# A change to a kernel

A Trainium2 kernel in raw Bass. Each change is traced through the code before it is run; then its result is given, and at the end why.

## The inputs

From the reference program:

~~~python
D_MODEL = 1024
BATCH = 1
SEQ = 512
DEPTH = 1
RET_HEADS = 4
RET_QK_DIM = 128
RET_V_DIM = 256
RET_CHUNK = 128
RET_QK_WIDTH = RET_HEADS * RET_QK_DIM
RET_V_WIDTH = RET_HEADS * RET_V_DIM
ROPE_BASE = 10000.0
SGU_GROUPS = 4
SGU_GROUP_DIM = 256
SGU_CHUNK = 128
SGU_WIDTH = SGU_GROUPS * SGU_GROUP_DIM
IN_WIDTHS = (RET_QK_WIDTH, RET_QK_WIDTH, RET_V_WIDTH, RET_V_WIDTH, SGU_WIDTH, SGU_WIDTH, D_MODEL, D_MODEL)
IN_WIDTH = 7168
IN_SPLITS = (512, 1024, 2048, 3072, 4096, 5120, 6144)
PEER_HEADS = 8
PEER_N_KEYS = 128
PEER_N_EXPERTS = PEER_N_KEYS * PEER_N_KEYS
PEER_KEY_DIM = 256
PEER_HALF = PEER_KEY_DIM // 2
PEER_TOPK = 16
PEER_TOKEN_BLOCK = 128
N_MOD = 6
EPS = 1e-6
_first_inputs = first_inputs
_narrow_inputs = first_inputs
CHUNK = 64
GDN_HEADS = 4
GDN_DK = 128
GDN_DV = 128
CONV_W = 4
GLA_HEADS = 4
GLA_DK = 64
GLA_DV = 128
GLA_RANK = 16
GLA_NORMALIZER = 16.0
HGRN_HEADS = 4
HGRN_EXPAND = 128
HGRN_DV = 128
LB_FLOOR = 1e-30
N_EXPERTS = 16
N_GROUPS = 4
def setup_inputs(seed=0):
    out = dict(first_inputs(seed))
    for name, value in second_inputs(seed + 1).items():
        if name != "x":
            out[name + "_2"] = value
    for name, value in third_inputs(seed + 2).items():
        if name != "x":
            out[name + "_3"] = value
    return out
def setup_inputs(seed=0):
    import zlib
    import numpy as np
    out = dict(_drawn_inputs(seed))
    spreads = {}
    factors = {}
    for name, (base, spread) in spreads.items():
        noise = np.random.default_rng([zlib.crc32(name.encode()), seed]).standard_normal(out[name].shape)
        drawn = base * np.exp(spread * noise) if base else spread * noise
        out[name] = __import__('jax').numpy.asarray(drawn.astype(out[name].dtype))
    for name, factor in factors.items():
        out[name] = (out[name] * factor).astype(out[name].dtype)
    return out
~~~

## The kernel

This version passes the check below. Parts that the changes do not touch are left out, as marked.

~~~python
from collections import namedtuple
from contextlib import ExitStack, contextmanager
from itertools import count
import numpy as np
import concourse.bass as bass
from concourse import mybir
F32 = mybir.dt.float32
U32 = mybir.dt.uint32
F32R = mybir.dt.float32r
ACT = mybir.ActivationFunctionType
ALU = mybir.AluOpType
AX = mybir.AxisListType
P = 128
SEQ = 512
NT = SEQ // P
D = 1024
KD = D // P
BANK = 512
# ... lines 19 to 28 left out
def stage(nc, name, *signals):
    sems = [nc.alloc_semaphore(f"{name}_{s}") for s in signals]
# ... lines 31 to 39 left out
def buffers(nc, **shapes):
    with ExitStack() as ctx:
        made = []
        for name, shape in shapes.items():
            shape, dtype = (shape, F32) if isinstance(shape, list) else shape
            made.append(place(nc, ctx, f"{name}_{next(NUMBERS)}", shape, dtype))
        yield made
# ... lines 47 to 50 left out
def over(nc, under, name, shape, dtype=F32):
# ... lines 52 to 54 left out
    half = cut.shape[1] // 2
# ... lines 56 to 58 left out
        c, half = divmod(core.loaded, 2)
# ... lines 60 to 69 left out
    first = core.taken
# ... lines 71 to 74 left out
    start, core.splits = core.splits, min(end, 2 * len(core.plan))
# ... lines 76 to 80 left out
def split_piece(nc, core, dve, c, half, cols=PIECE):
# ... lines 82 to 84 left out
        cols = core.plan[c][1][half].shape[1] * core.plan[c][1][half].shape[2]
# ... lines 86 to 93 left out
    cols = core.plan[c][1][half].shape[1] * core.plan[c][1][half].shape[2]
# ... lines 95 to 101 left out
    cols = core.plan[c][1][half].shape[1] * core.plan[c][1][half].shape[2]
# ... lines 103 to 125 left out
    for _ in range(number):
        next(steps, None)
def project(nc, core, name, xT, runs, kt=KD, loads=(), beside=None, aside=None, after=None, deferred=False):
# ... lines 129 to 284 left out
    def __init__(self, signals, tables, pe=None, act=None, dve=None, pool=None, loads=()):
        self.signals, self.tables, self.loads = signals, tables, loads
# ... lines 287 to 289 left out
        self.steps, self.done = part(eng, *sems) if part is not None else iter(()), 0
    def until(self, number):
        advance(self.steps, number - self.done)
        self.done = max(self.done, number)
    def rest(self):
        for _ in self.steps:
# ... lines 296 to 299 left out
    mine = lambda t: (2 * t, 2 * t + 1)
# ... lines 301 to 308 left out
    def copy(act, t, turned, copied):
        for n in mine(t):
            act.wait_ge(turned, n + 1)
            nc.scalar.copy(yT[0][transposed_bank(KD, n)], view(n)).then_inc(copied, 1)
# ... lines 313 to 319 left out
def project_along(nc, core, name, xT, runs, banks, side, kt=KD):
# ... lines 321 to 414 left out
        done = nc.vector.scalar_tensor_tensor(out[:, back:], u[:, 0:SEQ - back], tap(width - 1 - back), out[:, back:], ALU.mult, ALU.add)
# ... lines 416 to 425 left out
    for half in range(groups):
# ... lines 427 to 432 left out
    t, half = divmod(n, nf // 4)
# ... lines 434 to 436 left out
def copy_transposed(nc, core, act, nf, dst, transposed, copied=None):
    for n in range(NT * nf // 4):
        act.wait_ge(transposed, n + 1)
        done = nc.scalar.copy(dst[transposed_bank(nf, n)], transposed_view(core, n))
# ... lines 441 to 444 left out
        at = transposed_bank(nf, n)
        dve.wait_ge(copied, n + 1)
        nc.vector.tensor_tensor(parts[1][at], transposed_view(core, n), parts[0][at].bitcast(F32), ALU.subtract)
def transpose(nc, core, name, src, dst, nf=KD):
# ... lines 449 to 459 left out
def row_stats(nc, core, dve, src, mv, width, groups, first=0):
# ... lines 461 to 474 left out
def inverse_root(nc, core, pool, v, eps, ready, done, number=0):
# ... lines 476 to 479 left out
def norm(nc, core, name, src, dst, dstT, eps, rms, gain, shift, rows=()):
# ... lines 481 to 538 left out
def closing(nc, core, name, src, yT, how, x, h, eps, rms, gain, shift, loads=(), rows=()):
    first = take(core, name, 2)
# ... lines 541 to 718 left out
    rows = mod[:, 0:2, :].rearrange("p a f -> p (a f)")
# ... lines 720 to 817 left out
    signals = ("ada_used", "ada_landed0", "ada_landed1")
    def pool_part(pool, used, *landed):
        for n, (part, k) in enumerate(lines):
            if n >= 2:
                pool.wait_ge(used, n - 1)
            pool.dma_start(ring[:, n % 2, :], ada_lines(d, part, k)).then_inc(landed[n % 2], 16)
    def dve_part(dve, used, *landed):
        for n, (part, k) in enumerate(lines):
            dve.wait_ge(landed[n % 2], 16 * (n // 2 + 1))
            rows = mod[:, 2 * part:2 * part + 2, :].rearrange("p a f -> p (a f)")
            add_lines(nc, dve, rows, ring[:, n % 2, :], c_col[:, k:k + 1]).then_inc(used, 1)
            yield
# ... lines 830 to 834 left out
    H = RET_HEADS
    ra, rb, weights = core.row_b[:, 0:512], core.row_b[:, 512:1024], core.tmp
    decay = rot[:, :, 0:SEQ]
    rows = mod[:, 2:6, :].rearrange("p a f -> p (a f)")
    turned_bank = lambda n: core.ps[:, 4 + n % 2, :]
    loads = [(cosine[:], d["const_cos"]), (sine[:], d["const_sin"])]
    scores = lambda s: (core.ps[:, 0, :], core.ps[:, 1, 0:3 * P], core.ps[:, 2, 0:2 * P], core.ps[:, 1, 3 * P:4 * P])[s]
    turns = ((0, 1), (2, 2), (1, NT), (3, NT))
    out = lambda t: core.ps[:, 4 + t // 2, t % 2 * RET_DV:(t % 2 + 1) * RET_DV]
    signals = ("rotated", "transposed", "moved", "spread", "cleared", "decay_loaded", "scored", "weighted", "summed", "copied")
# ... lines 845 to 900 left out
    def pool_part(pool, loaded, rotated, transposed, moved, spread, cleared, decay_loaded, scored, weighted, summed, copied):
        pool.wait_ge(transposed, 2 * NT)
        pool.dma_start(decay, d["const_ret_decay"]).then_inc(decay_loaded, 16)
        yield
# ... lines 905 to 968 left out
    turn, copy, rest = turning(nc, core, y, yT, (4, 6))
    loads = [(core.row_a[:], d["ret_gn_g"][0, :].partition_broadcast(P)), (core.row_b[:], d["norm2_g"][0, :].partition_broadcast(P))]
    part = lambda g: y[:, g // RET_HEADS, (g % RET_HEADS) * RET_DV:(g % RET_HEADS + 1) * RET_DV]
    def pe_part(pe, loaded, gained, var_ready, root_ready, normed, turned, copied, cleared):
        for t in range(NT):
            pe.wait_ge(normed, t + 1)
            turn(pe, t, turned, cleared)
            yield
    def act_part(act, loaded, gained, var_ready, root_ready, normed, turned, copied, cleared):
        for t in range(NT):
            copy(act, t, turned, copied)
            yield
    def pool_part(pool, loaded, gained, var_ready, root_ready, normed, turned, copied, cleared):
        pool.wait_ge(loaded, 16 * len(loads))
        for t in range(2):
            nc.gpsimd.tensor_tensor(gate[:, t, :], gate[:, t, :], core.row_a[:], ALU.mult).then_inc(gained, 1)
        inverse_root(nc, core, pool, mv[:, :, 1:2], 1e-6, var_ready, root_ready)
        for t in range(2, NT):
            nc.gpsimd.tensor_tensor(gate[:, t, :], gate[:, t, :], core.row_a[:], ALU.mult).then_inc(gained, 1)
        yield
# ... lines 989 to 1013 left out
    turn, copy, rest = turning(nc, core, u, yT, (6, 4))
    loads = [(core.row_a[:], d["sgu_ln_g"][0, :].partition_broadcast(P)), (core.row_b[:], d["sgu_ln_b"][0, :].partition_broadcast(P)),
             (mixer_b[:], d["sgu_b_t"])]
    def pe_part(pe, loaded, masked, mixer_loaded, var_ready, root_ready, normed, mixed, gated, turned, copied, cleared):
        pe.wait_ge(masked, 1)
        for t in range(NT):
            pe.wait_ge(normed, t + 1)
            if t >= 2:
                pe.wait_ge(gated, t - 1)
            for g in range(SGU_GROUPS):
                mm = nc.tensor.matmul(mixed_at(t, g), mixer[:, g, :], gates[:, t, g * SGU_DIM:(g + 1) * SGU_DIM], start=True, stop=True)
            mm.then_inc(mixed, 1)
            yield
        for t in range(NT):
            pe.wait_ge(gated, NT)
            turn(pe, t, turned, cleared)
            yield
    def act_part(act, loaded, masked, mixer_loaded, var_ready, root_ready, normed, mixed, gated, turned, copied, cleared):
        for t in range(NT):
            copy(act, t, turned, copied)
            yield
    def pool_part(pool, loaded, masked, mixer_loaded, var_ready, root_ready, normed, mixed, gated, turned, copied, cleared):
        pool.dma_start(mixer[:], d["sgu_w_t"]).then_inc(mixer_loaded, 16)
        pool.wait_ge(mixer_loaded, 16)
        nc.gpsimd.affine_select(out=mixer[:], in_=mixer[:], compare_op=ALU.is_ge, fill=0.0, base=0,
                                pattern=[[0, SGU_GROUPS], [1, P]], channel_multiplier=-1).then_inc(masked, 1)
        inverse_root(nc, core, pool, mv[:, :, 1:2], 1e-6, var_ready, root_ready)
        yield
# ... lines 1042 to 1071 left out
    with buffers(nc, a=[P, NT, D], b=[P, NT, D], c=[P, NT, D]) as (a, b, c):
# ... lines 1073 to 1077 left out
        with buffers(nc, cosine=[P, NT, 64], sine=[P, NT, 64]) as (cosine, sine):
# ... lines 1079 to 1085 left out
        with buffers(nc, mixer=[P, SGU_GROUPS, P], mixer_b=[P, SGU_GROUPS]) as (mixer, mixer_b):
# ... lines 1087 to 1180 left out
    H, K, Q = UNIT_HEADS, TOPK, UNIT_PICKS
    rows = d["peer_uv"]
    gate2, product_tmp = mod[:, 5, :], mod[:, 4, :]
    first = take(core, "peer_q", UNITS)
# ... lines 1185 to 1192 left out
    with buffers(nc, qT=[P, PAIRS, SEQ], keysT=[P, PAIRS, PEER_KEYS], scores_even=[P, PAIRS, PEER_KEYS],
                 expert=([P, NT, PICKS], U32), sub_s=[P, UNIT_PAIRS, K], sub_i=([P, UNIT_PAIRS, K], U32), sub_f=[P, UNIT_PAIRS, K],
                 top_i=([P, H, K], U32), digit=([P, Q], U32), digit_f=[P, Q], key_f=[P, 2, Q], steps=[P, K],
                 total=[P, H], gates=[P, 2, PEER_HEADS, K], score=[P, PICKS], weight=[P, PICKS]) as (
            qT, keysT, scores_even, expert, sub_s, sub_i, sub_f, top_i, digit, digit_f, key_f, steps, total, gates, score, weight):
# ... lines 1198 to 1478 left out
                def early(batch):
                    for n in range(*EARLY_BATCHES[batch]):
                        dot(n)
# ... lines 1482 to 1578 left out
    with buffers(nc, mod=[P, 6, D], c_col=[P, KD]) as (mod, c_col):
# ... lines 1580 to 1600 left out
def strip(buf, s, lo=0, hi=None):
# ... lines 1602 to 1648 left out
def gated_heads(nc, core, y, gate, gain, width, before=None):
    f = y.shape[2]
    heads = f // width
    n = NT * heads
    mv = core.mv[:, 0:n, :]
    def pool_part(pool, var_ready, root_ready):
        inverse_root(nc, core, pool, mv[:, :, 1:2], 1e-6, var_ready, root_ready)
# ... lines 1656 to 1684 left out
GDN_HEADS, GDN_DK = 4, 128
LEVELS = 7
SMALL, SMALL_LEVELS = 32, 5
# ... lines 1688 to 1691 left out
def delta_scan(nc, core, d, qkvT, beta_row, g_row, g_tmp, dt_bias, a_rate, cols, masks, small_mask, u, vb, o, keys, attn, edge, diag, rhs):
    H, N = GDN_HEADS, 2 * GDN_HEADS
# ... lines 1694 to 1701 left out
    corners = [slice(SMALL * i, SMALL * (i + 1)) for i in range(P // SMALL)]
# ... lines 1703 to 1706 left out
    signals = ("picks", "squared", "unit_summed", "inverted", "rooted", "units_kept", "units_spread0", "units_spread1", "unit_scaled", "shifted", "logged", "rated", "scanned",
               "turned", "valued", "rows_kept", "spread0", "spread1", "edged", "decayed", "scored", "applied", "copied_blocks", "masked", "first", "scaled", "second", "updated",
               "widened", "gathered", "sided", "solved", "stored", "output", "copied")
# ... lines 1710 to 1738 left out
        for half in range(2):
# ... lines 1740 to 1859 left out
        for half in range(2):
# ... lines 1861 to 1874 left out
    def dve_part(dve, *sems):
# ... lines 1876 to 1935 left out
        for half in range(2):
# ... lines 1937 to 1968 left out
            for level in range(LEVELS):
# ... lines 1970 to 1977 left out
                for g in range(2):
# ... lines 1979 to 1982 left out
                    if level < SMALL_LEVELS:
# ... lines 1984 to 1986 left out
                        if level == SMALL_LEVELS - 1 and g == 1:
# ... lines 1988 to 1990 left out
                            done.then_inc(on.widened, 1)
# ... lines 1992 to 2012 left out
def keep_tokens(nc, core, d):
    def pool_part(pool, kept, zeroed):
        pool.dma_start(core.kept_h, core.h[:]).then_inc(kept, 16)
        nc.gpsimd.memset(core.one_row[:], 1.0)
        nc.gpsimd.memset(core.causal[:], 0.0)
        nc.gpsimd.memset(core.tile_row[:], 1.0).then_inc(zeroed, 1)
        pool.wait_ge(zeroed, 1)
        nc.gpsimd.affine_select(out=core.causal[:], in_=core.causal[:], compare_op=ALU.is_ge, fill=-1e30,
                                base=0, pattern=[[1, P]], channel_multiplier=-1)
        nc.gpsimd.memset(core.tile_row[:].rearrange("p (t n) -> p t n", t=NT)[:, :, 0], 0.0)
        pool.wait_ge(kept, 16)
    def dve_part(dve, kept, zeroed):
        yield
    return ("kept", "zeroed"), pool_part, dve_part, None, None
STASHED = ("ag", "bqk", "bv", "cf", "cq", "ci", "bg", "cg")
# ... lines 2028 to 2034 stand in the diff
            project(nc, core, "delta_in", core.hT, [
                ("aqkv", 3, "feature", ("conv", taps, None, 4, feature_tiles(qkvT))),
# ... lines 2037 to 2039 left out
        with buffers(nc, keys=[P, 2, PACKED], attn=[P, 2, PACKED], edge=[P, NT, P], diag=[P, 8, P], rhs=[P, 2, P]) as (
                keys, attn, edge, diag, rhs):
            stash = lambda name: (name, 1, "token" if name in ("ag", "bv", "ci") else "feature", ("stash", [core.stash[name]]))
            project_along(nc, core, "delta", core.hT, [stash("ag"), ("ma", 2, "token", ("act", ACT.Copy, columns(core.h))), stash("bqk"), stash("bv"),
                                                       stash("cf"), stash("cq"), stash("ci")], (6, 7),
                          delta_scan(nc, core, d, qkvT, beta_row, g_row, g_tmp, dt_bias, a_rate, cols, masks, small_mask, u, vb, o, keys, attn, edge, diag, rhs))
LAST = LEVELS
AHEAD = 3
DROPS = 4
# ... lines 2049 to 2055 stand in the diff
    pairs_of = lambda a, level: a.rearrange("p (b i) -> p b i", i=2 << level)
    older = lambda a, level: pairs_of(a, level)[:, :, 0:1 << level]
    newer = lambda a, level: pairs_of(a, level)[:, :, 1 << level:2 << level]
    close_set = lambda a, level: a.rearrange("p (b i) -> p b i", i=1 << level)
    far_pairs = [(s, t) for t in range(NT) for s in range(t)]
    FAR = len(far_pairs)
    steps = [(u, level) for u in range(len(units)) for level in (LAST, *range(LEVELS))]
    step_of = [step for step, (_, level) in enumerate(steps) if level != LAST]
# ... lines 2064 to 2072 stand in the diff
        far_spot = 4 if H == 1 else 3
        far_turns = [(n, part) for n in range(H) for part in range(2)]
        far_bank = lambda part: 5 + part if H == 1 else 5
        far_part = lambda part: slice(4 * part, min(4 * part + 4, FAR))
        def difference(eng, turn):
            u, level = steps[step_of[turn]]
            cum = units[u][3]
            last_old = pairs_of(cum, level)[:, :, (1 << level) - 1:1 << level]
            if level == 0:
# ... lines 2082 to 2089 stand in the diff
            pool.wait_ge(differed, 2)
            for turn in range(2, TURNS):
                u, level = steps[step_of[turn]]
                if turn >= DROPS:
                    pool.wait_ge(keyed, turn - DROPS + 1)
                if sums is not None and u:
                    pool.wait_ge(summed, u)
                difference(nc.gpsimd, turn).then_inc(differed, 1)
# ... lines 2098 to 2104 stand in the diff
                if level == LAST:
                    return
                turn = turn_of[step]
                heads, q, k, cum, last = units[u]
                if turn >= AHEAD:
                    dve.wait_ge(scored, step_of[turn - AHEAD] + 1)
                if 1 <= turn <= AHEAD:
                    dve.wait_ge(zeroed_keys, turn)
                dve.wait_ge(raised, turn + 1)
                if level:
                    nc.vector.tensor_tensor(older(keys[:, turn % AHEAD, :], level), older(drop[:, turn % DROPS, :], level), older(k, level), ALU.mult)
                nc.vector.tensor_tensor(close_set(queries[:, turn % AHEAD, :], level), newer(drop[:, turn % DROPS, :], level),
                                        newer(q, level), ALU.mult).then_inc(keyed, 1)
            def place_step(step):
# ... lines 2119 to 2140 stand in the diff
                for n, (s, t) in enumerate(far_pairs):
                    if t - s == 1:
                        done = nc.vector.tensor_copy(bias[:, n:n + 1], last[:, s:t])
                    else:
                        done = nc.vector.tensor_reduce(bias[:, n:n + 1], last[:, s:t], AX.X, ALU.add)
                dve.drain().then_inc(referred, 1)
            def far_keys(u):
                heads, q, k, cum, last = units[u]
                dve.wait_ge(raised_far, u + 1)
# ... lines 2150 to 2152 left out
                done.then_inc(far_ready, 1)
            difference(nc.vector, 0).then_inc(differed, 1)
            difference(nc.vector, 1).then_inc(differed, 1)
# ... lines 2156 to 2159 left out
            for step, (u, level) in enumerate(steps):
                spot = step % STEPS
# ... lines 2162 to 2167 left out
                if sums is not None and spot == 2 and u + 1 < len(units):
                    sums(dve, u + 1)
# ... lines 2170 to 2176 stand in the diff
                if level == LAST:
                    return
                turn = turn_of[step]
                act.wait_ge(differed, turn + 1)
# ... lines 2181 to 2183 left out
                done.then_inc(raised, 1)
            def raise_far(u):
                heads, q, k, cum, last = units[u]
                if u:
                    act.wait_ge(far_scored, 2 * H * u)
                act.wait_ge(referred, u + 1)
# ... lines 2190 to 2192 left out
                done.then_inc(raised_far, 1)
            def copy_far(u, n, part):
                act.wait_ge(far_scored, 2 * (H * u + n) + part + 1)
                if u:
                    act.wait_ge(output, u)
# ... lines 2198 to 2203 stand in the diff
                    done = nc.scalar.copy(o[:, :, col:col + P], core.ps[:, out_bank(u, n), :].rearrange("p (t f) -> p t f", t=NT))
                done.then_inc(stored, 1)
# ... lines 2206 to 2208 left out
            for step, (u, level) in enumerate(steps):
                spot = step % STEPS
                if step + 3 < len(steps):
                    raise_drop(step + 3)
                if spot == 0:
                    raise_far(u)
                if spot == 2 and u:
# ... lines 2216 to 2225 stand in the diff
                heads, q, k, cum, last = units[u]
                if step >= 2:
# ... lines 2228 to 2247 stand in the diff
                    for t in range(NT):
                        at = slice(t * P, (t + 1) * P)
                        nc.tensor.matmul(core.ps[:, out_bank(u, n), at], scores[:, u % 2, n, at], v[:, t, col:col + P], start=t == 0, stop=False)
            def score_far(u, n, part):
                r, rows, _ = units[u][0][n]
                number = 2 * (H * u + n) + part
                pe.wait_ge(far_ready, u + 1)
# ... lines 2255 to 2260 left out
            def apply_far(u):
# ... lines 2262 to 2266 left out
                mm.then_inc(output, 1)
            score(0)
            for step, (u, level) in enumerate(steps):
                spot = step % STEPS
# ... lines 2271 to 2282 left out
def gla_decay(nc, core, lr, qkT, w2, b2, logs, last):
    cum = core.tmp
    def pe_part(pe, spare, gated, shifted, logged):
        for u in range(2):
            nc.tensor.matmul(spare(u), w2[:, u * P:(u + 1) * P], lr[:], start=True, stop=True).then_inc(gated, 1)
    def act_part(act, gated, shifted, logged):
        for u in range(2):
            act.wait_ge(shifted, u + 1)
            nc.scalar.activation(cum[:, u, :], logs[:, u, :], ACT.Abs)
        act.drain()
        nc.scalar.activation(cum[:, 0:2, :], cum[:, 0:2, :], ACT.Exp, scale=-1.0)
        act.drain()
        nc.scalar.activation(cum[:, 0:2, :], cum[:, 0:2, :], ACT.Ln, bias=1.0).then_inc(logged, 1)
        yield
    def dve_part(spare):
        def part(dve, gated, shifted, logged):
            for u in range(2):
                dve.wait_ge(gated, u + 1)
                nc.vector.tensor_scalar(logs[:, u, :], spare(u), b2[:, u:u + 1], -1.0, ALU.add, ALU.mult).then_inc(shifted, 1)
# ... lines 2302 to 2312 left out
            for u in range(2):
                nc.vector.tensor_copy(last[:, u, :], cum[:, u, :].rearrange("p (t n) -> p t n", t=NT)[:, :, P - 1])
# ... lines 2315 to 2324 stand in the diff
    def act_part(act, differed, raised, bounded, logged, keyed):
        act.wait_ge(differed, 1)
        nc.scalar.activation(lb[:, EXP, :], lb[:, EXP, :], ACT.Exp).then_inc(raised, 1)
        yield
        act.wait_ge(bounded, 1)
        nc.scalar.activation(lb[:, LOG_LB, :], lb[:, TMP, :], ACT.Ln).then_inc(logged, 1)
        nc.scalar.activation(lb[:, LOG_REST, :], lb[:, REST, :], ACT.Ln).then_inc(logged, 1)
        yield
    def act_keys(act, come, differed, raised, bounded, logged, keyed):
        act.wait_ge(come, 16 * number)
        nc.scalar.activation(k[:], logs[:], ACT.Sigmoid, scale=-1.0).then_inc(keyed, 1)
        yield
        nc.scalar.activation(q[:], q[:], ACT.Silu).then_inc(keyed, 1)
        yield
    def dve_part(dve, differed, raised, bounded, logged, keyed):
        nc.vector.tensor_tensor(lb[:, EXP, :], lb[:, TMP, :], lb[:, TMP, :], ALU.subtract).then_inc(differed, 1)
        yield
        dve.wait_ge(raised, 1)
# ... lines 2343 to 2367 left out
def hgrn_decay(nc, core, logs, lb, last, tmp):
    H = 4
    def act_part(act, shifted, logged):
        nc.scalar.activation(tmp[:], logs[:], ACT.Abs)
        act.drain()
        nc.scalar.activation(tmp[:], tmp[:], ACT.Exp, scale=-1.0)
        act.drain()
        nc.scalar.activation(tmp[:], tmp[:], ACT.Ln, bias=1.0).then_inc(logged, 1)
        yield
        for h in range(H):
            act.wait_ge(shifted, h + 1)
            nc.scalar.activation(tmp[:, h, :], logs[:, h, :], ACT.Abs, bias=lb[:, MINUS_LOG_LB, h:h + 1])
        act.drain()
        nc.scalar.activation(tmp[:], tmp[:], ACT.Exp, scale=-1.0)
        act.drain()
        nc.scalar.activation(tmp[:], tmp[:], ACT.Ln, bias=1.0).then_inc(logged, 1)
        yield
    def dve_part(dve, shifted, logged):
# ... lines 2386 to 2389 left out
        for h in range(H):
            nc.vector.tensor_scalar(logs[:, h, :], logs[:, h, :], lb[:, LOG_REST, h:h + 1], None, ALU.add).then_inc(shifted, 1)
# ... lines 2392 to 2404 left out
def hgrn_sums(nc, dve, core, logs, last, h):
    dve.drain()
    nc.vector.tensor_tensor_scan(logs[:, h, :], core.tile_row[:], logs[:, h, :], 0.0, ALU.mult, ALU.add)
# ... lines 2408 to 2416 stand in the diff
def branch_features(nc, core, o, gate, gain, share, oT, squash_share, tables, loads, ahead, bound=None):
    heads = GDN_HEADS
    mv = core.mv[:, 0:NT * heads, :]
    bank = lambda t: core.ps[:, 4 + t, :]
    view = lambda t: bank(t).rearrange("p (f t) -> p f t", f=4)
    signals = ("squashed", "var_ready", "root_ready", "normed", "turned", "copied", "come")
# ... lines 2423 to 2425 left out
    def pe_part(pe, loaded, squashed, var_ready, root_ready, normed, turned, copied, come, *more):
        for t in range(NT):
            pe.wait_ge(normed, t + 1)
            for f in range(4):
                mm = nc.tensor.transpose(bank(t)[:, f * P:(f + 1) * P], o[:, t, f * P:(f + 1) * P], core.ident[:])
            mm.then_inc(turned, 1)
            yield
    def act_part(act, loaded, squashed, var_ready, root_ready, normed, turned, copied, come, *more):
# ... lines 2434 to 2442 left out
        for t in range(NT):
            act.wait_ge(turned, t + 1)
            nc.scalar.copy(oT[0][:, :, t * P:(t + 1) * P], view(t)).then_inc(copied, 1)
# ... lines 2446 to 2452 left out
    def pool_part(pool, loaded, squashed, var_ready, root_ready, normed, turned, copied, come, *more):
        inverse_root(nc, core, pool, mv[:, :, 1:2], 1e-6, var_ready, root_ready)
        for dst, src in ahead:
            pool.dma_start(dst, src).then_inc(come, 16)
        if ahead:
            pool.wait_ge(come, 16 * len(ahead))
        yield
    def dve_part(dve, loaded, squashed, var_ready, root_ready, normed, turned, copied, come, *more):
# ... lines 2461 to 2486 left out
def second_mixer(nc, core, d):
    with buffers(nc, o=[P, NT, SEQ], gain=[P, P], lr=[16, SEQ]) as (o, gain, lr):
        def close(name, gain_name, gate_name, runs, out_plan, squash_share, ahead=(), bound=None, decay=None):
# ... lines 2490 to 2496 left out
                        aside=decay(gate) if decay is not None else None, deferred=bound is not None)
        stash = lambda name: (name, 1, "token", ("stash", [core.stash[name]]))
# ... lines 2499 to 2517 stand in the diff
                loads=[(core.h[:], core.kept_h)], rows=[(core.row_a[:], d["ln1_g_2"][0]), (core.row_b[:], d["ln1_b_2"][0])])
EXPERTS, GROUPS, MEMBERS, FF = 16, 4, 4, 256
def choose_experts(nc, core, d, combine, chosen):
    first = take(core, "router", 1)
    start = plan_splits(core, 2 * core.taken)
    n = NT * GROUPS
    with buffers(nc, score_row=[EXPERTS, SEQ], score=[P, NT, EXPERTS], sel=[P, NT, EXPERTS], bias=[P, EXPERTS], pair_sums=[P, n, 6], best=[P, n], beats=[P, n, 4, 4],
                 same=[P, n, 4, 4], rank=[P, n, 4], g_rank=[P, n], total=[P, NT], before=[P, 4, 4]) as (
            score_row, score, sel, bias, pair_sums, best, beats, same, rank, g_rank, total, before):
        with stage(nc, "choose", "loaded", "squashed", "turned") as (block, loaded, squashed, turned):
            @block.sync
            def _(sp):
                sp.dma_start(bias[:], d["router_bias_2"].partition_broadcast(P)).then_inc(loaded, 16)
# ... lines 2531 to 2551 left out
            def ranks(dve, values, out, count, lists):
                mine = values.unsqueeze(3).to_broadcast([P, lists, count, count])
# ... lines 2554 to 2598 left out
    with buffers(nc, before=[P, P], resets=[P, NT, EXPERTS], order=[P, NT, EXPERTS], number=[P, EXPERTS], whole=([P, EXPERTS], U32),
                 tiles=[P, EXPERTS], base=[P, EXPERTS], place_f=[P, NT, EXPERTS], mine=[P, NT, EXPERTS], part=[P, NT, EXPERTS],
                 row_f=[P, NT, 2], slot_steps=[P, ROW_TILES], piece_steps=[P, PIECES], reached=[P, ROW_TILES, EXPERTS],
                 owner=[P, ROW_TILES]) as (
            before, resets, order, number, whole, tiles, base, place_f, mine, part, row_f, slot_steps, piece_steps, reached, owner), \
# ... lines 2604 to 2677 left out
    turn = {piece: n for n, piece in enumerate(taken)}
    with buffers(nc, combine=[P, NT, EXPERTS], chosen=[P, NT, EXPERTS], rows_of=([P, NT, 2], U32), share_of=[P, NT, 2],
                 pieces_of=([P, ROW_TILES, PIECES], U32)) as (combine, chosen, rows_of, share_of, pieces_of):
# ... lines 2681 to 2948 left out
S_HEADS, S_HEADDIM, S_GROUPS = 16, 64, 4
# ... lines 2950 to 2962 left out
    def pool_part(pool, loaded, spread0, spread1, spread2, edged, decayed, scored, applied, summed, finished):
        spread = (spread0, spread1, spread2)
        for h in range(heads):
            if h >= ROW_SLOTS:
                pool.wait_ge(decayed, h - ROW_SLOTS + 1)
            pool.dma_start(row[:, h % ROW_SLOTS, :], rows[h, :].partition_broadcast(P)).then_inc(spread[h % ROW_SLOTS], 16)
        yield
# ... lines 2970 to 2989 left out
    def act_part(act, loaded, spread0, spread1, spread2, edged, decayed, scored, applied, summed, finished):
        for h in range(heads):
            act.wait_ge(edged, h + 1)
            if h >= 3:
                act.wait_ge(summed, h - 2)
            decay_strips(nc, row[:, h % ROW_SLOTS, :], edges(h), lambda s: bias(h, s), weights[:, h % 3])
            act.drain().then_inc(decayed, 1)
            yield
# ... lines 2998 to 3028 left out
    def pe_part(pe, loaded, squashed, var_ready, root_ready, normed, turned, copied, cleared):
        for t in range(NT):
            pe.wait_ge(normed, t + 1)
            turn(pe, t, turned, cleared)
            yield
    def act_part(act, loaded, squashed, var_ready, root_ready, normed, turned, copied, cleared):
        for t in range(NT):
            nc.scalar.activation(gate[:, t, :], gate[:, t, :], func).then_inc(squashed, 1)
            yield
        for t in range(NT):
            copy(act, t, turned, copied)
            yield
    def pool_part(pool, loaded, squashed, var_ready, root_ready, normed, turned, copied, cleared):
        for q in range(2):
            inverse_root(nc, core, pool, mv[:, 2 * heads * q:2 * heads * (q + 1), 1:2], 1e-6, var_ready, root_ready, q)
            yield
# ... lines 3045 to 3084 left out
    def act_part(act, rows_ready, shifted, logged, raised):
        act.wait_ge(shifted, 2)
        nc.scalar.activation(sum_row[:], f_row[:], ACT.Abs)
        nc.scalar.activation(cs_row[:], dt_row, ACT.Abs)
        act.drain()
        nc.scalar.activation(sum_row[:], sum_row[:], ACT.Exp, scale=-1.0)
        nc.scalar.activation(cs_row[:], cs_row[:], ACT.Exp, scale=-1.0)
        nc.scalar.activation(a_rate[:], a_rate[:], ACT.Exp)
        act.drain()
        nc.scalar.activation(sum_row[:], sum_row[:], ACT.Ln, bias=1.0).then_inc(logged, 1)
        nc.scalar.activation(cs_row[:], cs_row[:], ACT.Ln, bias=1.0)
        act.drain().then_inc(logged, 1)
        yield
        act.wait_ge(raised, 1)
        nc.scalar.activation(sum_row[:], sum_row[:], ACT.Exp)
        yield
# ... lines 3101 to 3244 left out
DOWN_ORDER = (0, 1, 2, 3, 5, 4)
# ... lines 3246 to 3423 left out
def plan_three(d):
# ... lines 3425 to 3440 left out
    tiles = lambda lo, hi: rows[lo * P:hi * P, :].rearrange("(k p) n -> p k n", p=P)
# ... lines 3442 to 3445 left out
def build(nc, d, out):
    core = Core()
    core.plan, core.loaded, core.taken, core.splits = plan_one(d) + plan_two(d) + plan_three(d), 0, 0, 0
    with ExitStack() as ctx:
# ... lines 3450 to 3471 left out
        with stage(nc, "start", "zeroed") as (block, zeroed):
            @block.gpsimd
            def _(pool):
                nc.gpsimd.memset(core.minus_half[:], -0.5)
                nc.gpsimd.memset(core.ones[:], 1.0)
                nc.gpsimd.memset(core.ident[:], 0.0).then_inc(zeroed, 1)
# ... lines 3478 to 3492 left out
        core.stash = {name: nc.dram_tensor(f"stash_{name}", (P, NT, BANK), F32, kind="Internal").ap() for name in STASHED}
# ... lines 3494 to 3498 left out
def constants():
# ... lines 3500 to 3504 left out
    lag = np.arange(SEQ)[None, :] - np.arange(P)[:, None]
    decay = np.where(lag[:, None, :] >= 0, gamma[None, :, None] ** np.maximum(lag, 0)[:, None, :], 0.0)
    row = np.arange(P)
# ... lines 3508 to 3514 stand in the diff
            "const_ret_decay": decay.astype(np.float32)}
def column_tiles(v):
    return np.ascontiguousarray(v.reshape(-1, P).T)
# ... lines 3518 to 3522 left out
def laid_out(inputs):
# ... lines 3524 to 3535 left out
    into = np.concatenate([a.pop("w_gate_2")[0], a.pop("w_up_2")[0]], -1).reshape(EXPERTS, KD, P, 2 * FF)
# ... lines 3537 to 3539 left out
    w2, w3 = a["w_in_2"][0], a["w_in_3"][0]
# ... lines 3541 to 3566 left out
~~~

## The check

Each version is built for the chip and then run in the instruction-level simulator with its race detector on. The run must end, and the outputs must be finite and agree with the reference within bounds. A version can fail by a data race, a semaphore race, a deadlock, NaN or inf, wrong values, a read of memory that it has not written, or a refusal by the build. The simulator fills memory that was never written with NaN and refuses most reads of bytes that still belong to an earlier tile. The race detector takes semaphore waits and drains, with what follows from them, as order. Queue order serves between TensorE's matmuls and transposes, except in the row-tile case below; on another engine it does not order a compute instruction's write after an earlier compute instruction's read, whatever the distance. It also counts as data races, when nothing orders them, two engines on one PSUM bank and 32-partition quadrant, reads included; two matmuls from different row tiles of one tiling mode into one bank and quadrant; and two Pool instructions in which different Q7 cores both read or both write the same 16 partitions, the cores being counted from each operand's start partition. A wait on an engine's compute instruction covers its earlier compute instructions. Most reads of SBUF or PSUM bytes last written under another tensor's name are refused, padding included.

## Change 1, to the kernel above

~~~diff
--- before.py
+++ after.py
@@ -2028,7 +2028,7 @@
 def delta_branch(nc, core, d, lr, o):
     H = GDN_HEADS
     with buffers(nc, qkvT=[P, 3 * H, SEQ], beta_row=[H, SEQ], g_row=[H, SEQ], g_tmp=[H, SEQ], dt_bias=[H, 1], a_rate=[H, 1],
-                 cols=[P, 3, H, NT], masks=[P, LEVELS, P], small_mask=[P, SMALL_LEVELS, SMALL]) as (
+                 cols=[P, 3, H, NT], masks=[P, LEVELS, P], small_mask=[P, SMALL_LEVELS + 1, SMALL]) as (
             qkvT, beta_row, g_row, g_tmp, dt_bias, a_rate, cols, masks, small_mask):
         u, vb = core.x[:, :, 0:H * P], core.x[:, :, H * P:2 * H * P]
         with buffers(nc, taps=[P, 4, 3 * H]) as (taps,):
@@ -2049,7 +2049,7 @@
 GLA_ORDER = {"first": [1], "pe": [0, 1, 3, 5, 7, 9, 11, 13], "dve": [16], "act": [4, 8, 12, 16]}
 HGRN_ORDER = {"cast": [1, 2], "first": [3, 6], "pe": [4, 6, 9, 12, 16, 20, 24, 28], "dve": [27], "act": [11, 14, 26, 30]}
 STEPS = LEVELS + 1
-def channel_decay(nc, core, name, units, v, o, masks, runs, tables, sums=None):
+def channel_decay(nc, core, name, units, v, o, masks, small_mask, runs, tables, sums=None):
     H = len(units[0][0])
     HALF = SEQ // 2
     tiles = lambda a: a.rearrange("p (t n) -> p t n", t=NT)
@@ -2064,9 +2064,10 @@
     turn_of = {step: turn for turn, step in enumerate(step_of)}
     TURNS = len(step_of)
     drop = over(nc, core.row_a, f"{name}_drop", [P, DROPS, SEQ])
-    with buffers(nc, keys=[P, AHEAD, SEQ], queries=[P, AHEAD, HALF], scores=[P, 2, H, SEQ], q_tile=[P, SEQ], far=[P, FAR, P],
-                 bias=[P, FAR], cross=[P, H, FAR, P]) as (keys, queries, scores, q_tile, far, bias, cross):
-        signals = ("zeroed_keys", "zeroed_scores", "summed", "differed", "raised", "keyed", "scored", "placed", "referred", "raised_far", "far_ready",
+    corners = [slice(SMALL * i, SMALL * (i + 1)) for i in range(P // SMALL)]
+    with buffers(nc, keys=[P, AHEAD, SEQ], queries=[P, AHEAD, HALF], scores=[P, 2, H, SEQ], small=[P, 2, H, NT * SMALL], q_tile=[P, SEQ], far=[P, FAR, P],
+                 bias=[P, FAR], cross=[P, H, FAR, P]) as (keys, queries, scores, small, q_tile, far, bias, cross):
+        signals = ("zeroed_keys", "zeroed_scores", "summed", "differed", "raised", "keyed", "scored", "placed", "widened", "referred", "raised_far", "far_ready",
                    "far_scored", "crossed", "output", "stored")
         out_bank = lambda u, n: (0, 7)[(u + n) % 2]
         score_bank = lambda step: 1 + H * (step % 2)
@@ -2082,8 +2083,9 @@
                 return eng.tensor_tensor(newer(drop[:, turn % DROPS, :], 0), newer(cum, 0), last_old, ALU.subtract)
             return eng.tensor_tensor(pairs_of(drop[:, turn % DROPS, :], level), pairs_of(cum, level),
                                      last_old.to_broadcast([P, SEQ >> (level + 1), 2 << level]), ALU.subtract)
-        def pool_part(pool, loaded, zeroed_keys, zeroed_scores, summed, differed, raised, keyed, scored, placed, referred, raised_far, far_ready,
+        def pool_part(pool, loaded, zeroed_keys, zeroed_scores, summed, differed, raised, keyed, scored, placed, widened, referred, raised_far, far_ready,
                   far_scored, crossed, output, stored):
+            nc.gpsimd.memset(small[:], 0.0).then_inc(zeroed_scores, 1)
             nc.gpsimd.memset(scores[:, 0], 0.0).then_inc(zeroed_scores, 1)
             for turn in range(1, AHEAD + 1):
                 nc.gpsimd.memset(keys[:, turn % AHEAD, :], 0.0).then_inc(zeroed_keys, 1)
@@ -2098,7 +2100,7 @@
                 if turn == 4:
                     nc.gpsimd.memset(scores[:, 1], 0.0).then_inc(zeroed_scores, 1)
             yield
-        def dve_part(dve, loaded, zeroed_keys, zeroed_scores, summed, differed, raised, keyed, scored, placed, referred, raised_far, far_ready,
+        def dve_part(dve, loaded, zeroed_keys, zeroed_scores, summed, differed, raised, keyed, scored, placed, widened, referred, raised_far, far_ready,
                   far_scored, crossed, output, stored):
             def key_step(step):
                 u, level = steps[step]
@@ -2119,22 +2121,23 @@
                 u, level = steps[step]
                 dve.wait_ge(scored, step + 1)
                 if step % STEPS == 0:
-                    dve.wait_ge(zeroed_scores, min(u + 1, 2))
+                    dve.wait_ge(zeroed_scores, min(u + 2, 3))
                     if u >= 2:
                         dve.wait_ge(output, u - 1)
+                        dve.wait_ge(widened, u - 1)
                 else:
                     dve.wait_ge(placed, step)
+                first = score_bank(step)
+                come = core.ps[:, first:first + H, :].rearrange("p n (t c) -> p (n t) c", t=NT)
                 if level == LAST:
-                    for n in range(H):
-                        done = nc.vector.copy_predicated(tiles(scores[:, u % 2, n, :]), core.ident[:].bitcast(U32).unsqueeze(1).to_broadcast([P, NT, P]),
-                                                         tiles(core.ps[:, score_bank(step) + n, :]))
+                    mask = small_mask[:, SMALL_LEVELS, :].bitcast(U32).unsqueeze(1).to_broadcast([P, H * NT, SMALL])
+                    done = nc.vector.copy_predicated(small[:, u % 2].rearrange("p n (t c) -> p (n t) c", t=NT), mask, come[:, :, 0:SMALL])
                 else:
-                    half = 1 << level
-                    into = scores[:, u % 2].rearrange("p n (t b i) -> p (n t) b i", t=NT, i=2 * half)[:, :, :, half:2 * half]
-                    mask = newer(masks[:, level, :], level).bitcast(U32).unsqueeze(1).to_broadcast([P, H * NT, P // (2 * half), half])
-                    first = score_bank(step)
-                    come = core.ps[:, first:first + H, :].rearrange("p n (t c) -> p (n t) c", t=NT)[:, :, 0:P // 2].rearrange("p t (b i) -> p t b i", i=half)
-                    done = nc.vector.copy_predicated(into, mask, come)
+                    half, size = 1 << level, SMALL if level < SMALL_LEVELS else P
+                    into = (small if level < SMALL_LEVELS else scores)[:, u % 2].rearrange("p n (t b i) -> p (n t) b i", t=NT, i=2 * half)[:, :, :, half:2 * half]
+                    mask = newer((small_mask if level < SMALL_LEVELS else masks)[:, level, :], level).bitcast(U32).unsqueeze(1).to_broadcast(
+                        [P, H * NT, size // (2 * half), half])
+                    done = nc.vector.copy_predicated(into, mask, come[:, :, 0:size // 2].rearrange("p t (b i) -> p t b i", i=half))
                 done.then_inc(placed, 1)
             def refer(u):
                 last = units[u][4]
@@ -2170,7 +2173,7 @@
                     dve.drain().then_inc(summed, 1)
                 place_step(step)
                 yield
-        def act_part(act, loaded, zeroed_keys, zeroed_scores, summed, differed, raised, keyed, scored, placed, referred, raised_far, far_ready,
+        def act_part(act, loaded, zeroed_keys, zeroed_scores, summed, differed, raised, keyed, scored, placed, widened, referred, raised_far, far_ready,
                   far_scored, crossed, output, stored):
             def raise_drop(step):
                 u, level = steps[step]
@@ -2198,6 +2201,14 @@
                 mine = far_part(part)
                 width = mine.stop - mine.start
                 nc.scalar.copy(cross[:, n, mine, :], core.ps[:, far_bank(part), 0:width * P].rearrange("p (n t) -> p n t", n=width)).then_inc(crossed, 1)
+            def widen(u):
+                act.wait_ge(placed, STEPS * u + 1 + SMALL_LEVELS)
+                if u >= 2:
+                    act.wait_ge(output, u - 1)
+                for at in corners:
+                    done = nc.scalar.copy(scores[at, u % 2].rearrange("p n (t c) -> p (n t) c", t=NT)[:, :, at],
+                                          small[at, u % 2].rearrange("p n (t c) -> p (n t) c", t=NT))
+                done.then_inc(widened, 1)
             def finish(u):
                 act.wait_ge(output, u + 1)
                 for n, (_, _, col) in enumerate(units[u][0]):
@@ -2216,10 +2227,12 @@
                     finish(u - 1)
                 if far_spot < spot <= far_spot + 2 * H:
                     copy_far(u, *far_turns[spot - far_spot - 1])
+                if spot == STEPS - 1:
+                    widen(u)
                 yield
             finish(len(units) - 1)
             yield
-        def pe_part(pe, loaded, zeroed_keys, zeroed_scores, summed, differed, raised, keyed, scored, placed, referred, raised_far, far_ready,
+        def pe_part(pe, loaded, zeroed_keys, zeroed_scores, summed, differed, raised, keyed, scored, placed, widened, referred, raised_far, far_ready,
                   far_scored, crossed, output, stored):
             def score(step):
                 u, level = steps[step]
@@ -2228,20 +2241,32 @@
                     pe.wait_ge(placed, step - 1)
                 if level == LAST:
                     for t in range(NT):
-                        at = slice(t * P, (t + 1) * P)
-                        for n, (r, rows, _) in enumerate(heads):
-                            mm = nc.tensor.matmul(core.ps[:, score_bank(step) + n, at], k[r:r + rows, at], q[r:r + rows, at], start=True, stop=True)
+                        for at in corners:
+                            mine = slice(t * P + at.start, t * P + at.stop)
+                            for n, (r, rows, _) in enumerate(heads):
+                                mm = nc.tensor.matmul(core.ps[at, score_bank(step) + n, t * P:t * P + SMALL], k[r:r + rows, mine], q[r:r + rows, mine],
+                                                      start=True, stop=True, tile_position=(r, at.start))
                 else:
                     turn = turn_of[step]
                     pe.wait_ge(keyed, turn + 1)
                     near = keys[:, turn % AHEAD, :] if level else k
+                    close = queries[:, turn % AHEAD, :]
                     for t in range(NT):
-                        for n, (r, rows, _) in enumerate(heads):
-                            mm = nc.tensor.matmul(core.ps[:, score_bank(step) + n, t * P:t * P + P // 2], near[r:r + rows, t * P:(t + 1) * P],
-                                                  queries[r:r + rows, turn % AHEAD, t * P // 2:(t + 1) * P // 2], start=True, stop=True)
+                        if level < SMALL_LEVELS:
+                            for i, at in enumerate(corners):
+                                lo = t * P // 2 + i * SMALL // 2
+                                for n, (r, rows, _) in enumerate(heads):
+                                    mm = nc.tensor.matmul(core.ps[at, score_bank(step) + n, t * P:t * P + SMALL // 2],
+                                                          near[r:r + rows, t * P + at.start:t * P + at.stop], close[r:r + rows, lo:lo + SMALL // 2],
+                                                          start=True, stop=True, tile_position=(r, at.start))
+                        else:
+                            for n, (r, rows, _) in enumerate(heads):
+                                mm = nc.tensor.matmul(core.ps[:, score_bank(step) + n, t * P:t * P + P // 2], near[r:r + rows, t * P:(t + 1) * P],
+                                                      close[r:r + rows, t * P // 2:(t + 1) * P // 2], start=True, stop=True)
                 mm.then_inc(scored, 1)
             def apply(u):
                 pe.wait_ge(placed, STEPS * (u + 1))
+                pe.wait_ge(widened, u + 1)
                 if u >= 3 - H:
                     pe.wait_ge(stored, u + H - 2)
                 for n, (_, _, col) in enumerate(units[u][0]):
@@ -2315,10 +2340,10 @@
             yield
         return part
     return ("gated", "shifted", "logged"), None, dve_part, act_part, pe_part
-def gla_branch(nc, core, o, masks, qkT, v, last, runs):
+def gla_branch(nc, core, o, masks, small_mask, qkT, v, last, runs):
     cum = core.tmp
     units = [([(0, 64, 2 * u * P), (64, 64, (2 * u + 1) * P)], qkT[:, u, :], qkT[:, 2 + u, :], cum[:, u, :], last[:, u, :]) for u in range(2)]
-    channel_decay(nc, core, "gla", units, v, o, masks, runs, GLA_ORDER)
+    channel_decay(nc, core, "gla", units, v, o, masks, small_mask, runs, GLA_ORDER)
 LB, LOG_LB, MINUS_LOG_LB, REST, LOG_REST, EXP, TMP = range(7)
 def hgrn_bound(nc, core, k, q, logs, lb, number):
     H = 4
@@ -2408,9 +2433,9 @@
     dve.drain()
     nc.vector.tensor_copy(last[:, h, :], logs[:, h, :].rearrange("p (t n) -> p t n", t=NT)[:, :, P - 1])
     dve.drain()
-def hgrn_branch(nc, core, o, masks, q, k, logs, v, last, runs):
+def hgrn_branch(nc, core, o, masks, small_mask, q, k, logs, v, last, runs):
     units = [([(0, P, h * P)], q[:, h, :], k[:, h, :], logs[:, h, :], last[:, h, :]) for h in range(4)]
-    channel_decay(nc, core, "hgrn", units, v, o, masks, runs, HGRN_ORDER, lambda dve, h: hgrn_sums(nc, dve, core, logs, last, h))
+    channel_decay(nc, core, "hgrn", units, v, o, masks, small_mask, runs, HGRN_ORDER, lambda dve, h: hgrn_sums(nc, dve, core, logs, last, h))
 BRANCH_FEATURES = {"pe": [0, 0, 0, 0, 0, 0, 2, 3, 3, 4, 4, 4, 4, 4, 4, 4], "dve": [4, 5, 9], "act": [1, 1, 3, 4, 6, 6, 6, 6]}
 GLA_FEATURES = {"pe": [0, 0, 0, 0, 0, 0, 2, 3], "dve": [5], "act": [2, 3, 5, 6]}
 HGRN_FEATURES = {"pe": [0, 0, 0, 0, 0, 0, 2, 3], "dve": [5], "act": [1, 1, 3, 4]}
@@ -2499,19 +2524,19 @@
         early = lambda name: (name, 1, "token", ("act", ACT.Copy, columns(core.h)))
         share = lambda name: (name, 1, "token", ("act", ACT.Sigmoid, lambda t, j: columns(core.h)(t, 1)))
         delta_branch(nc, core, d, lr, o)
-        with buffers(nc, masks=[P, LEVELS, P], qkT=[P, 4, SEQ], v=[P, NT, SEQ], w2=[16, 256], b2=[P, 2], logs=[P, 2, SEQ], last=[P, 2, NT]) as (
-                masks, qkT, v, w2, b2, logs, last):
+        with buffers(nc, masks=[P, LEVELS, P], small_mask=[P, SMALL_LEVELS + 1, SMALL], qkT=[P, 4, SEQ], v=[P, NT, SEQ], w2=[16, 256], b2=[P, 2], logs=[P, 2, SEQ], last=[P, 2, NT]) as (
+                masks, small_mask, qkT, v, w2, b2, logs, last):
             close("gdn", "gdn_norm_2", "ag", [stash("bg"), stash("cg")], "br_a", True,
-                  [(qkT[:], core.stash["bqk"]), (v[:], core.stash["bv"]), (w2[:], d["gla_w2_2"][0]), (b2[:], d["gla_b2_c_2"]), (masks[:], d["const_levels"])],
+                  [(qkT[:], core.stash["bqk"]), (v[:], core.stash["bv"]), (w2[:], d["gla_w2_2"][0]), (b2[:], d["gla_b2_c_2"]), (masks[:], d["const_levels"]), (small_mask[:], d["const_small"])],
                   decay=lambda gate: gla_decay(nc, core, lr, qkT, w2, b2, logs, last))
-            gla_branch(nc, core, o, masks, qkT, v, last, [early("mb")])
-        with buffers(nc, masks=[P, LEVELS, P], q=[P, 4, SEQ], logs=[P, 4, SEQ], v=[P, NT, SEQ], k=[P, 4, SEQ], last=[P, 4, NT], lb=[P, 7, 4]) as (
-                masks, q, logs, v, k, last, lb):
-            inputs = [(logs[:], core.stash["cf"]), (q[:], core.stash["cq"]), (v[:], core.stash["ci"]), (masks[:], d["const_levels"])]
+            gla_branch(nc, core, o, masks, small_mask, qkT, v, last, [early("mb")])
+        with buffers(nc, masks=[P, LEVELS, P], small_mask=[P, SMALL_LEVELS + 1, SMALL], q=[P, 4, SEQ], logs=[P, 4, SEQ], v=[P, NT, SEQ], k=[P, 4, SEQ], last=[P, 4, NT], lb=[P, 7, 4]) as (
+                masks, small_mask, q, logs, v, k, last, lb):
+            inputs = [(logs[:], core.stash["cf"]), (q[:], core.stash["cq"]), (v[:], core.stash["ci"]), (masks[:], d["const_levels"]), (small_mask[:], d["const_small"])]
             close("gla", "gla_norm_2", "bg", [share("mb")], "br_b", False, inputs,
                   bound=(hgrn_bound(nc, core, k, q, logs, lb, len(inputs)), (lb[:, TMP, :], d["hgrn_lb_c_2"])),
                   decay=lambda gate: hgrn_decay(nc, core, logs, lb, last, gate))
-            hgrn_branch(nc, core, o, masks, q, k, logs, v, last, [early("mc")])
+            hgrn_branch(nc, core, o, masks, small_mask, q, k, logs, v, last, [early("mc")])
         close("hgrn", "hgrn_norm_2", "cg", [share("mc")], "br_c", False)
     with buffers(nc, yT=([P, 2, KD, SEQ], F32R)) as (yT,):
         closing(nc, core, "out2", core.x, two_parts(yT), ("axpy", ALPHA), core.h, core.x, 1e-5, False, core.row_a[:], core.row_b[:],
@@ -3508,7 +3533,8 @@
     levels = [(row[:, None] // (2 * b) == row[None, :] // (2 * b)) & (row[:, None] % (2 * b) < b) & (row[None, :] % (2 * b) >= b)
               for b in (2 ** n for n in range(LEVELS))]
     order = np.arange(MEMBERS)
-    small = np.concatenate([np.stack(levels, 1)[SMALL * i:SMALL * (i + 1), 0:SMALL_LEVELS, SMALL * i:SMALL * (i + 1)] for i in range(P // SMALL)], 0)
+    kinds = np.stack(levels[0:SMALL_LEVELS] + [np.eye(P, dtype=bool)], 1)
+    small = np.concatenate([kinds[SMALL * i:SMALL * (i + 1), :, SMALL * i:SMALL * (i + 1)] for i in range(P // SMALL)], 0)
     later = {"const_levels": np.stack(levels, 1), "const_small": small, "const_before": order[None, :] < order[:, None]}
     later = {k: np.ascontiguousarray(v).astype(np.float32) for k, v in later.items()}
     return {**later, "const_cos": tokens(np.cos(ang)), "const_sin": tokens(np.sin(ang)),
~~~

### Trace

1. Hunks in order.
 - `delta_branch`: `small_mask` grows to [P, 6, 32].
 - `channel_decay`: new argument `small_mask`, new buffer `small` [P, 2, H, 128], new semaphore `widened`, and `corners`.
 - `pool_part`: a memset of `small` with an increment of `zeroed_scores`.
 - `place_step`: levels LAST and 0 to 4 go to `small`, levels 5 and 6 to `scores`; waits `min(u + 2, 3)` and `widened`.
 - ACT: `widen(u)` copies four diagonal corners of `small` into `scores`, called at spot 7.
 - PE: `score` uses 32-column tiles for LAST and levels 0 to 4; `apply` waits on `widened`.
 - Callers pass and load `small_mask`. `constants` adds a sixth kind, the 32x32 identity.

2. Mask data. `kinds` stacks levels 0 to 4 and eye(128), giving [128, 6, 128]; each corner slice is [32, 6, 32] and the concatenation is [128, 6, 32]. All three SBUF masks have 6 x 32, so the DMA shapes agree. GLA's load is in `close`'s list, and HGRN's is in `inputs`, whose `len(inputs)` feeds `number`; the pool part waits `16 * len(ahead)`. The new mask therefore has a writer under its own name before use. Delta's own load line is left out.

3. Shapes at level 4, H=2. half = 16, size = 32. `into` is [P, 8, 1, 16], from columns 16 to 31 of each 32-column block of `small`. The mask is [P, 8, 1, 16]. `come[:, :, 0:16]` splits into [P, 8, 1, 16]. Level 0: half = 1, 16 pairs, 16 columns, again equal. Level 5: size 128, half 32, two blocks, `come` 0:64. LAST: `come` 0:32 against the [P, 8, 32] mask. All agree.

4. Do the matmuls write what is read? For t=1, i=3, the stationary columns are 224:256 and the output is partitions 96:128, columns 128:144. The queries start at lo = 64 + 48 = 112 and run to 128. The compact query array keeps half of each 32-token block, so 16 queries per corner is correct. Four corners cover all 128 partitions of columns 0:16, and LAST writes 32 columns. No unwritten PSUM is read.

5. Row tiles. In GLA head 0 uses row 0 and bank 1 or 3; head 1 uses row 64 and bank 2 or 4. `score_bank(step) + n` keeps one row start per bank. HGRN has r=0 and K=128 throughout. The output's start partition 0/32/64/96 equals the column position, as the Trainium skill's TensorE page requires. Two row tiles never meet in a score bank here.

6. Zeroing. Pool increments once for `small` (1), once for `scores[:, 0]` (2), and at turn 4 for `scores[:, 1]` (3). DVE waits 2 at u=0 and 3 from u=1. ACT's widen reaches these through `placed`. The increments come from one engine in order, so the thresholds name unique instructions.

7. Reuse of `small`. At u=2 DVE waits `widened` >= 1, meaning widen(0) has finished reading slot 0. At u=3 it waits 2. Lower-triangle entries stay zero because the masks never select them, and every selected entry is refreshed per unit. The values carried by widen are right.

8. Deadlock? widen(0) waits `placed` >= 6, met by steps 0 to 5. Key work for these needs `raised` from `raise_drop(step + 3)`, issued by ACT at iteration 2 for step 5, well before spot 7. At u=2 widen(2) waits `output` >= 1, and apply(0) needs only widen(0). No cycle appears in printed lines; the placing of `apply` is left out.

9. Is widen ordered against DVE's writes to the same `scores` slot? Unit 0, H=1: widen(0) starts at `placed` >= 8*0 + 1 + 5 = 6, so steps 0 to 5 (LAST, levels 0 to 4) are done. Step 6 (level 5) and step 7 (level 6) still have to be placed. Both use `scores[:, u % 2]` with `into` over all 128 partitions: level 5 takes columns 32:64 and 96:128 of each tile, level 6 takes columns 64:128.
 widen writes partitions 32:64 x columns 32:64, partitions 64:96 x columns 64:96, and partitions 96:128 x columns 96:128. The output patterns therefore overlap: corner 1 with level 5, corner 2 with level 6, corner 3 with both.

10. Does some other chain close it? From DVE to ACT: the last ACT work before widen is `raise_drop(10)`, turn 8, waiting `differed` >= 9. Pool's turn 8 waits `keyed` >= 5, a key step for level 4, and that says nothing about placing steps 6 or 7. Far copies wait on `far_scored`; PE's score(7) itself waits only `placed` >= 6. No printed wait carries `placed` 7 or 8.
 From ACT to DVE: placing step 7 waits `scored` >= 8 and `placed` >= 7; score(7) waits `keyed` for turn 6, whose `raised` comes from ACT's iteration 4, before widen. DVE's wait on `widened` comes only at u=2. Neither direction is ordered.

11. Do the predicate masks separate them? At level 5 the mask selects partition % 64 < 32 with column % 64 >= 32; at level 6, partition < 64 with column >= 64. Neither set touches a diagonal corner, so the selected bytes differ and final values would be right. The instruction still names the whole pattern as its destination, with unselected elements kept. A detector that records operand patterns sees ACT and DVE writing the same bytes unordered; one that records selected elements would not. The Trainium skill does not say which bytes a predicated copy touches.

12. Other neighbours. `apply` waits both `placed` 8(u+1) and `widened` u+1, so PE reads after both writers. widen's own `output` wait protects the old scores, and ACT reads `small` after level 4 is placed, while later small writes to that slot wait for `widened`. ACT starts at 0, 32, 64, 96 with 32 partitions, SBUF to SBUF, which is element-aligned. Growth is 1 or 2 KiB for `small` plus 768 bytes of mask; no total can be formed.

13. Weighing. Tile arithmetic, zeroing and reuse all close. What remains open is the pair of step 9: widen against the level 5 and level 6 copies, unordered on every schedule and in every unit, with overlapping destination patterns whose actual selected elements are disjoint. The forecast is a data race report, with a pass possible if predicated writes are tracked per element.

Verdict before the run: it fails with a data race (chance of passing: 36 in 100).

### Result

The version failed with a data race.

~~~text
RaceCondition: Single-core race (core 0)
WRITE(scores_72) without proper synchronization with prior op WRITE(scores_72) which is DVE instruction #3199, but this WRITE is only synchronized with DVE instructions through #3198.
Prior Instruction I-18115 : DVE CopyPredicated wait:S[gla_placed]>=6 out=[dt.float32@scores_72_set+32:[[2048, 128], [64, 16], [1, 32]]] in=[dt.uint32@masks_59_set+672:[[896, 128], [0, 8], [64, 2], [1, 32]], dt.float32@psum_set+512:[[4096, 128], [128, 8], [1, 64]]]  update:S[gla_placed]++1
Current Instruction I-18239 : ACT TensorCopy out=[dt.float32@scores_72_set+65568:[[2048, 32], [128, 8], [1, 32]]] in=[dt.float32@small_73_set+16384:[[512, 32], [1, 256]]] 
~~~

## Trying a fix

Step 9 found it: DVE #3199, waiting `gla_placed` >= 6, is the level 5 copy; ACT I-18239 is corner 1 of `widen(0)`, offset 65568, synchronized only through #3198. `widen` must follow the unit's last placement, `STEPS * (u + 1)`, which also covers level 6.

~~~diff
--- before.py
+++ after.py
@@ -2203,5 +2203,5 @@
                 nc.scalar.copy(cross[:, n, mine, :], core.ps[:, far_bank(part), 0:width * P].rearrange("p (n t) -> p n t", n=width)).then_inc(crossed, 1)
             def widen(u):
-                act.wait_ge(placed, STEPS * u + 1 + SMALL_LEVELS)
+                act.wait_ge(placed, STEPS * (u + 1))
                 if u >= 2:
                     act.wait_ge(output, u - 1)
~~~

The count 8(u+1) puts both writes to `scores` before `widen`, in `gla` and `hgrn` alike; `apply` still waits for both engines. The new risk is deadlock, since ACT waits longer. `raise_drop` and the unit's far copies come before `widen`, and placing step 8u+7 needs no later ACT work in printed lines. Left-out interleaving with the projection, or a fault later in the run, could still show. No space changes. Chance of passing: 85 in 100.

The patched version passed the check.

The pass confirms that the later wait closes the reported pair and brings no deadlock; it was not run on a chip. It cures the fault by ordering all eight placements of a unit before `widen`. It gives up the overlap of `widen` with levels 5 and 6. Another place would be `place_step`: DVE waiting for `widened` before level 5 would order the pair the other way, which no run tested. Whether that would deadlock depends on left-out lines: in GLA, `copy_far` comes before `widen` at spot 7 and waits for a far scoring whose place in PE's order is not printed.

## Why change 1 failed

The deciding rule is borne out by the message: the race detector counts a predicated copy's whole destination pattern as written, whatever its mask selects. Before the change, after Pool's memsets, only DVE wrote `scores`: each placement but a unit's first waited for the one before through `placed`, and the first, from the third unit on, waited for `output` before it reused the slot. On a chip, data would be lost only if a predicated copy rewrites unselected elements, which these runs leave open.

The trace in hindsight. The forecast was right, and step 9 decided it, naming corner 1 with level 5. The result settles step 11's doubt: the checker takes the whole pattern.

Step 8, "apply(0) needs only widen(0)", is false: it also waits `placed` >= 8. The step also rested on the left-out placing of `apply`.

Step 10, "the last ACT work before widen is `raise_drop(10)`", is false for GLA: with `far_spot` 3, spot 7 also runs `copy_far` for head 1, part 1, which waits `far_scored` >= 4. Where PE issues that scoring is left out; the message confirms that no later `placed` reached ACT.

Step 11, "partition % 64 < 32 with column % 64 >= 32", is incomplete: both must lie in the same 64-block.

To carry over. When another engine's copy is started before the remaining masked copies into the same buffer, compare the full destination patterns of those predicated copies, not their selected elements, with its output, and look for a wait that covers each overlap.
